# A change to a kernel

A Trainium2 kernel in raw Bass. Each change is traced through the code before it is run; then its result is given, and at the end why.

## The inputs

From the reference program:

~~~python
D_MODEL = 1024
BATCH = 1
SEQ = 256
DEPTH = 2
RET_HEADS = 4
RET_QK_DIM = 128
RET_V_DIM = 256
RET_CHUNK = 128
SB_HEADS = 8
SB_HEAD_DIM = 128
SB_BLOCK = 128
D_FF = 4 * D_MODEL
ROPE_BASE = 10000.0
NORM_EPS = 1e-6
GN_EPS = 1e-5
RET_QK = RET_HEADS * RET_QK_DIM
RET_V = RET_HEADS * RET_V_DIM
SB_W = SB_HEADS * SB_HEAD_DIM
IN_SIZES = (RET_QK, RET_QK, RET_V, RET_V, SB_W, SB_W, SB_W, D_MODEL, D_MODEL)
D_IN = RET_QK * 2 + RET_V * 2 + SB_W * 3 + D_MODEL * 2
DEPTH_2 = 1
D_MIX = D_MODEL
POOL_WINDOWS = (2, 4, 8, 16)
POOL_GROUPS = len(POOL_WINDOWS)
POOL_CH = 64
POOL_WIDTH = POOL_GROUPS * POOL_CH
MAX_WIN = max(POOL_WINDOWS)
HGRN_WIDTH = D_MIX - POOL_WIDTH
HGRN_HEAD_DIM = 128
HGRN_HEADS = HGRN_WIDTH // HGRN_HEAD_DIM
CHUNK = 64
D_FF_2 = 4 * D_MODEL
RMS_EPS = 1e-5
IN_WIDTH = POOL_WIDTH + 4 * HGRN_WIDTH
_drawn_inputs = setup_inputs
def setup_inputs(seed=0):
    out = dict(first_inputs(seed))
    for name, value in second_inputs(seed + 1).items():
        if name != "x":
            out[name + "_2"] = value
    return out
def setup_inputs(seed=0):
    import zlib
    import numpy as np
    out = dict(_drawn_inputs(seed))
    spreads = {}
    factors = {'hgrn_norm_g_2': 2.67}
    for name, (base, spread) in spreads.items():
        noise = np.random.default_rng([zlib.crc32(name.encode()), seed]).standard_normal(out[name].shape)
        drawn = base * np.exp(spread * noise) if base else spread * noise
        out[name] = __import__('jax').numpy.asarray(drawn.astype(out[name].dtype))
    for name, factor in factors.items():
        out[name] = (out[name] * factor).astype(out[name].dtype)
    return out
~~~

## The kernel

This version passes the check below. Parts that the changes do not touch are left out, as marked.

~~~python
import math
from contextlib import ExitStack
import numpy as np
import concourse.bass as bass
from concourse import mybir
F32 = mybir.dt.float32
F32R = mybir.dt.float32r
U32 = mybir.dt.uint32
U8 = mybir.dt.uint8
ALU = mybir.AluOpType
ACT = mybir.ActivationFunctionType
X_AXIS = mybir.AxisListType.X
P = 128
D = 1024
T = 256
# ... lines 16 to 19 left out
RET_H, SB_H, HG_H = 4, 8, 6
# ... lines 21 to 51 left out
    def count(self, more=0, per=1):
        v = self.fixed // per + more
        for reg, stride in self.terms:
            v = reg * (stride // per) + v
        return v
def constants():
# ... lines 58 to 70 left out
    before = (s < t).astype(f)
    mask = np.concatenate([before, np.ones((P, P), f), before], 1)
    mask = np.where(mask > 0, f(0.0), f(NEVER)).astype(f)
    later = (s > t).astype(f)
    square = np.stack([np.eye(P, dtype=f), np.full((P, P), 1.0 / T, f), later, np.ones((P, P), f)], 1)
    levels = np.zeros((P, TILES, MASKS), f)
    for n, m in enumerate(LEVELS[:MASKED]):
# ... lines 78 to 81 left out
    for g, w in enumerate(WINDOWS):
# ... lines 83 to 85 left out
def build(nc, x, w_in, p_ret, p_sb, w_out, w_up, w_down, g_mix, g_mlp, g_final, norm_mix_g_2, w_in_2, pool_w_2,
# ... lines 87 to 89 left out
    with ctx:
        SLAB = 207 * 1024
        slab = ctx.enter_context(nc.sbuf_tensor("slab", [P, SLAB], U8))
        ROW = 2048
        base = -(-slab_base(nc, SLAB) // ROW) * ROW
        at = [0]
        def place(name, shape, dtype, offset=None):
            size = int(np.prod(shape[1:])) * mybir.dt.size(dtype)
            if offset is None:
                offset = at[0]
                at[0] += -(-size // 32) * 32
            assert base + offset + size <= slab_base(nc, 0), name
            return nc.alloc_sbuf_tensor_at(name, shape, dtype, offset=base + offset)
        PIECE = 2048
        HALVES = slice(0, PIECE // 2), slice(PIECE // 2, PIECE)
        raw_at = at[0]
        raw = place("raw", [P, SLOTS, PIECE], F32)
        w_lo = place("w_lo", [P, SLOTS, PIECE], F32R, raw_at)
        w_hi = place("w_hi", [P, SLOTS, PIECE], F32R)
        xs = place("xs", [P, TILES, D], F32)
        hT = place("hT", [P, KT, 2 * T], F32R)
        gain = place("gain", [P, 2, D], F32)
        htok_at = at[0]
        htok = place("htok", [P, TILES, D], F32)
        gain_row_at = htok_at + D * 4
        carry = place("carry", [P, 2, 2, T], F32)
        gain_row = place("gain_row", [P, D], F32, gain_row_at)
        ones_row = place("ones_row", [P, P], F32, gain_row_at + D * 4)
        sumsq = place("sumsq", [P, 4], F32)
        wide_sums = place("wide_sums", [P, 4], F32)
        wide_scale = place("wide_scale", [P, 2], F32)
        row_sumsq = place("row_sumsq", [P, 2], F32)
        row_scale = place("row_scale", [P, 2], F32)
        row_bias = place("row_bias", [P, 2], F32)
        meansq = place("meansq", [P, 2], F32)
        rstd = place("rstd", [P, 2], F32)
        powers = place("powers", [P, 2], F32)
        rms_eps = place("rms_eps", [P, 1], F32)
        norm_eps = place("norm_eps", [P, 2], F32)
        gn_eps = place("gn_eps", [P, 1], F32)
        v_sums = place("v_sums", [P, 2 * TILES], F32)
        sq_r = place("sq_r", [P, 4, P], F32R, at[0])
        sq_c = place("sq_c", [P, 4, P], F32)
        ident, mean_w = (sq_c[:, i, :] for i in (0, 1))
        later, ones = sq_r[:, 2, :], sq_r[:, 3, :]
        rope_c = place("rope_c", [P, 2, T], F32)
        levels_c = place("levels_c", [P, TILES, MASKS], F32)
        hcol = place("hcol", [P, 8, HG_H], F32)
        pool_w = place("pool_w", [P, 2, P], F32)
        at[0] = -(-at[0] // ROW) * ROW
        mix_c_at = at[0]
        decay_c = place("decay_c", [P, RET_H, CAUSAL], F32)
        mask_c = place("mask_c", [P, CAUSAL], F32)
        at[0] = -(-at[0] // ROW) * ROW
        sb_at = at[0]
        sbqk = place("sbqk", [P, SB_H // 2, 4, T], F32)
        sbT = place("sbT", [P, SB_H, 2 * T], F32R, sb_at)
        sbv = place("sbv", [P, TILES, D], F32)
        ret_at = at[0]
        retqkv = place("retqkv", [P, RET_H, 4, T], F32)
        retT = place("retT", [P, RET_H * 2, 2 * T], F32R, ret_at)
        u_at = at[0]
        gr = place("gr", [P, KT, T], F32)
        squares_at = at[0]
        gates = place("gates", [P, 2, KT, T], F32)
        zs = place("zs", [P, 2, CAUSAL], F32, htok_at)
# ... lines 156 to 161 stand in the diff
        ry = place("ry", [P, 2, 2, T], F32)
        rest_hi = place("rest_hi", [P, 2, CAUSAL], F32R, at[0])
# ... lines 164 to 169 stand in the diff
        uT = place("uT", [P, 3, 2, 2 * T], F32R, u_at)
        us = place("us", [P, 2, T], F32, y_at)
        junk = place("junk", [P, 2, HALF], F32, y_at)
        usq = place("usq", [P, 2, T], F32, y_at + 2 * T * 4)
        wide = place("wide", [P, TILES, D], F32, squares_at)
        wide_sq = place("wide_sq", [P, TILES, D], F32, squares_at + TILES * D * 4)
        counts_c = place("counts_c", [P, 2, T], F32, htok_at)
        at[0] = mix_c_at
        hz = place("hz", [P, TILES, HG_H, P], F32)
        ho = place("ho", [P, HG_H, T], F32, mix_c_at)
        he_at = at[0]
        he = place("he", [P, TILES, HG_H, P], F32)
        hg = place("hg", [P, HG_H, T], F32, he_at)
        hk_at = at[0]
        hk = place("hk", [P, TILES, HG_H, P], F32)
        o_scale = place("o_scale", [P, HG_H, T], F32, hk_at)
        yT_at = at[0]
        k_ring = place("k_ring", [P, K_RING, TILES, HG_H, P], F32)
        yT = place("yT", [P, KT, 2 * T], F32R, yT_at)
        aside_raw = place("aside_raw", [P, PIECE], F32, yT_at)
        aside_lo = place("aside_lo", [P, PIECE], F32R, yT_at)
        aside_hi = place("aside_hi", [P, PIECE], F32R, yT_at + PIECE * 4)
        k_cross = place("k_cross", [P, HG_H, P], F32)
        hq_at = at[0]
        hq = place("hq", [P, TILES, HG_H, P], F32)
        o_square = place("o_square", [P, HG_H, T], F32, hq_at)
        qp = place("qp", [P, TILES, HG_H, P], F32)
        spans = [hz] + [place(f"span{m}", [P, TILES, HG_H, P // m], F32) for m in LEVELS[1:]]
        hv = place("hv", [P, TILES, HG_H * P], F32)
        st = place("st", [P, TILES, HG_H, P], F32)
        cross = place("cross", [P, HG_H, P], F32)
        htmp = place("htmp", [P, 2, T], F32)
        pads = place("pads", [P, 5, 2, PAD + T], F32)
        pmix = place("pmix", [P, 2, T], F32)
        LB_LOGIT, LB_EXP, LB, ONE_LESS, HNORM, PSCALE, LB_INV, LB_P = range(8)
        ps = ctx.enter_context(nc.psum_tensor("ps", [P, 8, HALF], F32))
        def sem(name):
            return ctx.enter_context(nc.semaphore(name))
        raw_in = [sem(f"raw_in{i}") for i in range(SLOTS)]
        hi_ready = sem("hi_ready")
        lo_ready = sem("lo_ready")
        piece_used = sem("piece_used")
        pair_act = sem("pair_act")
        pair_free = sem("pair_free")
        consts_in, decay_in, masks_in = sem("consts_in"), sem("decay_in"), sem("masks_in")
        x_in = [sem("x_in0"), sem("x_in1")]
        ident_in, row_in, row_spread, first_half = (sem(n) for n in ("ident_in", "row_in", "row_spread", "first_half"))
        gain_in = [sem("gain_in0"), sem("gain_in1")]
        small_set = sem("small_set")
        x_ready, row_gained = sem("x_ready"), sem("row_gained")
        sq_ready = sem("sq_ready")
        wide_ready, wide_sq_ready, wide_step = (sem(n) for n in ("wide_ready", "wide_sq_ready", "wide_step"))
        mean_ready = sem("mean_ready")
        rstd_ready, root_log, wide_bias, wide_log, wide_root = (
            sem(n) for n in ("rstd_ready", "root_log", "wide_bias", "wide_log", "wide_root"))
        h_ready = sem("h_ready")
        h_hi, h_lo, row_sq, row_mean, row_ready = (sem(n) for n in ("h_hi", "h_lo", "row_sq", "row_mean", "row_ready"))
        h_turned = sem("h_turned")
        out_full = sem("out_full")
        down_full = sem("down_full")
        z_full, z_masked, z_abs, sb_exp, softplus, log_beta, neg_log_rest = (
            sem(n) for n in ("z_full", "z_masked", "z_abs", "sb_exp", "softplus", "log_beta", "neg_log_rest"))
        after_full, log_weight, weight_exp, sb_out, sb_hi, sb_lo = (
            sem(n) for n in ("after_full", "log_weight", "weight_exp", "sb_out", "sb_hi", "sb_lo"))
        ret_summed, square_rounded = sem("ret_summed"), sem("square_rounded")
        rest_rounded, rest_split = sem("rest_rounded"), sem("rest_split")
        turned, rope_cos, rope_sin, rope_done = (sem(n) for n in ("turned", "rope_cos", "rope_sin", "rope_done"))
        v_summed, ret_scores, ret_decayed, ret_out, ret_squared, ret_var = (
            sem(n) for n in ("v_summed", "ret_scores", "ret_decayed", "ret_out", "ret_squared", "ret_var"))
        ret_log, ret_rstd, ret_normed, ret_gated, ret_hi, ret_lo = (
            sem(n) for n in ("ret_log", "ret_rstd", "ret_normed", "ret_gated", "ret_hi", "ret_lo"))
        gate_clamped, gate_exp, gate_soft, gate_max, gate_sig, gate_done = (
            sem(n) for n in ("gate_clamped", "gate_exp", "gate_soft", "gate_max", "gate_sig", "gate_done"))
        branch_a, branch_b, merged, merged_hi, merged_lo = (
            sem(n) for n in ("branch_a", "branch_b", "merged", "merged_hi", "merged_lo"))
        u_squared, u_hi, u_lo = (sem(n) for n in ("u_squared", "u_hi", "u_lo"))
        consts2_in, cols_in, pads_zero, pool_w_zero, pool_w_in = (
            sem(n) for n in ("consts2_in", "cols_in", "pads_zero", "pool_w_zero", "pool_w_in"))
        lb_step, pool_step, pool_full, pool_hi = (
            sem(n) for n in ("lb_step", "pool_step", "pool_full", "pool_hi"))
        f_clamped, f_exp, f_soft, f_sig, f_k, f_done, span_done = (
            sem(n) for n in ("f_clamped", "f_exp", "f_soft", "f_sig", "f_k", "f_done", "span_done"))
        silu_clamped, silu_exp, silu_soft, silu_sig, silu_done, g_scaled = (
            sem(n) for n in ("silu_clamped", "silu_exp", "silu_soft", "silu_sig", "silu_done", "g_scaled"))
        q_ready, k_even, k_odd, pairs_full, placed_dve, placed_act = (
            sem(n) for n in ("q_ready", "k_even", "k_odd", "pairs_full", "placed_dve", "placed_act"))
        o_full, o_copied, o_squared, o_mean, o_log, o_rstd, o_normed, o_gated, o_hi, y_lo = (
            sem(n) for n in ("o_full", "o_copied", "o_squared", "o_mean", "o_log", "o_rstd", "o_normed", "o_gated",
                             "o_hi", "y_lo"))
# ... lines 259 to 264 stand in the diff
                                           ("wout", 4))
                 for i in range(n)]
        MIXER[4:12] = [(name, i) for i in range(4) for name in ("sbq", "sbk")]
        assert len(MIXER) == MIX_PIECES
        def mixer_piece(k):
            return MIXER[k]
        def mixer_use(k):
            return sum(1 for name, i in MIXER[:k] if name not in ("sbv", "rv") or i % 2)
        def use_of(name, i, L):
            return Place(mixer_use(MIXER.index((name, i))), (L, LAYER_USES))
        BY_TILE = [(0, 0), (0, 1), (1, 0), (1, 1)]
        def token_bank(t, c):
            return 4 + 2 * t + c
        GATES = {"rg": 0, "ga": 4, "gb": 8, "psb": 12}
        GATE_OUT = [None] * 4 + [(0, i) for i in range(4)] + [(1, i) for i in range(4)]
        def gate_at(kind, i):
            return GATES[kind] + i
        def stages(k):
            todo = []
            for name, at_piece in (("sb_after", 9), ("sb_out", 11), ("sb_rest", 8), ("sb_logs", 7), ("sb_scores", 6)):
                for p in range(SB_H // 2):
                    if k == at_piece + 3 * p:
                        todo.append((name, p))
            if k in (18, 19):
                todo.append(("rotate", k - 18))
            for name, at_piece in (("ret_var", 26), ("ret_out", 24), ("ret_scores", 22)):
                for h in range(RET_H):
                    if k == at_piece + 2 * h:
                        todo.append((name, h))
            return todo
        def swapped(i):
            return gates[:, 0, 0:4, :] if i else ry[:, :, :, :].rearrange("p a e t -> p (a e) t")
        def ring_piece(k):
            assert k != 1
            return Place(DEPTH * LAYER_PIECES + k - (k > 1))
        def mixer2_piece(k):
            for name, n in (("f", 3), ("q", 3), ("pool", 1), ("v", 3), ("g", 3), ("wout", 4)):
                if k < n:
                    return name, k
# ... lines 304 to 317 left out
        def blocks(tile, m, later):
            start, to_other = (m, ROW_HEADS - m) if later else (0, ROW_HEADS + m)
            return strided(tile, start, (to_other, TILES), (2 * m, ROW_HEADS // (2 * m)), (1, m))
        def other(n, later):
            m = LEVELS[n]
            count = ROW_HEADS // m
            start, to_other = (1, count - 1) if later else (0, count + 1)
            v = strided(spans[n], start, (to_other, TILES), (2, count // 2), (1, 1))
            return v.to_broadcast([P, TILES, count // 2, m])
        def keys_from(n, later, half):
            m = LEVELS[n]
            if n:
                start, step = later * ROW_HEADS, m
            else:
                start, step = (ROW_HEADS, m - ROW_HEADS) if later else (0, ROW_HEADS + m)
            return strided(k_level(n), start + half * 2 * m, (4 * m, ROW_HEADS // (4 * m)), (step, 2), (1, m))
        def keys_to(n, later, half):
            m = LEVELS[n]
            start, step = (0, ROW_HEADS + m) if later == half else (ROW_HEADS, m - ROW_HEADS)
# ... lines 337 to 348 left out
        def _(sp):
# ... lines 350 to 361 left out
            def mlp_loads(piece, up, down, beside=None):
# ... lines 363 to 374 left out
                for j, source in enumerate((ups[14], ups[15], downs[13], downs[14], downs[15])):
# ... lines 376 to 385 left out
            sp.dma_start(sq_c[:, 0, :], square[:, 0]).then_inc(ident_in, 16)
            for L in range(DEPTH):
                for k in range(MIX_PIECES):
# ... lines 389 to 409 left out
                    if k == 3 and L == 0:
                        sp.dma_start(sq_c[:, 1:4, :], square[:, 1:4]).then_inc(masks_in, 16)
# ... lines 412 to 426 left out
                    if k == 16 and L == 1:
                        sp.wait_ge(pool_w_zero, 1)
                        for g in range(len(WINDOWS)):
                            lo = 64 * (g % 2)
                            sp.dma_start(pool_w[lo:lo + 64, g // 2, lo:lo + 64], pool_w_2[0, g]).then_inc(pool_w_in, 16)
# ... lines 432 to 459 left out
        def _(pe):
            def mm(o, lhsT, rhs, start, stop):
                return pe.matmul(o, lhsT, rhs, start=start, stop=stop)
# ... lines 463 to 466 left out
            def across(piece, use, moving):
# ... lines 468 to 470 left out
                for m in range(2):
                    for k in range(KT):
                        c = k * 256 + m * P
                        mm(ps[:, 2 * use.slot(2) + m, :], w_hi[:, s, c:c + P], moving[:, k, :], k == 0, False)
                pe.wait_ge(lo_ready, piece.count(1))
                for m in range(2):
                    for k in range(KT):
                        c = k * 256 + m * P
                        last = mm(ps[:, 2 * use.slot(2) + m, T:2 * T], w_lo[:, s, c:c + P], moving[:, k, 0:T], False,
                                  k == KT - 1)
                last.then_inc(piece_used, 1)
            def three(o, stationary, t, hi, lo, start, stop):
                a, b = stationary[:, t * P:(t + 1) * P], stationary[:, T + t * P:T + (t + 1) * P]
                mm(o, a, hi, start, False)
                mm(o, a, lo, False, False)
                return mm(o, b, hi, False, stop)
# ... lines 487 to 492 left out
            def hi_products(piece, use, t):
# ... lines 494 to 502 left out
                for m in range(2):
                    bank = ps[:, 2 * use.slot(2) + m, :].rearrange("p (s t) -> p s t", s=2)
                    for k in range(KT):
                        both = hT[:, k, :].rearrange("p (s t) -> p s t", s=2)
                        mm(bank[:, :, tokens], w[:, k * 256 + m * P:k * 256 + (m + 1) * P],
                           both[:, :, tokens], t == 0 and k == 0, False)
            def lo_products(piece, use):
# ... lines 510 to 515 left out
                for m in range(2):
                    bank = ps[:, 2 * use.slot(2) + m, T:2 * T]
                    for k in range(KT):
                        last = mm(bank, w[:, k * 256 + m * P:k * 256 + (m + 1) * P], hT[:, k, 0:T], False, k == KT - 1)
# ... lines 520 to 531 left out
            def down_products(piece, slot, t, c, first, last_one):
                hi, lo = split_ready(piece)
                for k in range(2):
                    w = slice(k * D + c * HALF, k * D + (c + 1) * HALF)
                    last = three(ps[:, 4 + 2 * t + c, :], uT[:, slot, k, :], t, hi[:, w], lo[:, w],
# ... lines 537 to 543 left out
            def mlp(n, stage, piece, use, then=None):
# ... lines 545 to 555 left out
                for t in range(TILES):
                    for j, slot in enumerate((1, 0, 2)):
# ... lines 558 to 568 left out
            def out_products(piece, i, t, moving):
                hi, lo = split_ready(piece)
                for k in range(4):
                    w = slice(k * HALF, (k + 1) * HALF)
                    last = three(ps[:, 4 + 2 * t + i % 2, :], moving[:, 4 * (i // 2) + k, :], t, hi[:, w], lo[:, w],
# ... lines 574 to 586 left out
            def causal(bank, lhs0, lhs1, rhs):
                mm(bank[:, 0:T], lhs0, rhs, True, True)
                return mm(bank[:, T:CAUSAL], lhs1, rhs[:, P:T], True, True)
            pe.wait_ge(small_set, 7)
            pe.wait_ge(row_in, 16)
            for c in range(2):
                mm(ps[:, 2 + c, :], ones_row[0:1, :], gain_row[0:1, c * HALF:(c + 1) * HALF], True, True).then_inc(row_spread, 1)
            pe.wait_ge(pool_w_zero, 1)
            for n in (2 * P, P):
                mm(ps[:, 1, 0:n], pool_w[:, 0, :], pool_w[:, :, :].rearrange("p b c -> p (b c)")[:, 0:n], True, True)
            pe.wait_ge(ident_in, 16)
            for L in range(DEPTH):
                mixer_norm = Place(0, (L, 2))
                if not L:
                    turn_tile(mixer_norm, 0, 0)
                    turn_tile(mixer_norm, 0, 1)
                    mm(ps[:, 1, 0:P], pool_w[:, 0, :], pool_w[:, 0, :], True, True)
                def stage(name, i):
                    pair, head = Place(i, (L, SB_H // 2)), Place(i, (L, RET_H))
# ... lines 606 to 610 left out
                        last.then_inc(z_full, 1)
                    elif name == "sb_after":
                        pe.wait_ge(rest_split, pair.count(1))
                        pe.wait_ge(square_rounded, 1)
                        if i:
                            pe.wait_ge(sb_lo, pair.count(0))
                        for j in range(2):
                            bank = ps[:, 6 + j, :]
                            hi, lo = rest_hi[:, j, :], rest_lo[:, j, :]
                            mm(bank[:, 0:CAUSAL], later, hi, True, False)
                            mm(bank[:, 0:CAUSAL], later, lo, False, False)
                            mm(bank[:, P:T], ones, hi[:, T:CAUSAL], False, False)
                            last = mm(bank[:, P:T], ones, lo[:, T:CAUSAL], False, True)
                        last.then_inc(after_full, 1)
                    elif name == "sb_out":
                        pe.wait_ge(weight_exp, pair.count(1))
                        pe.wait_ge(pair_free, use_of("sbv", 2 * (i // 2), L).count(3))
                        for j in range(2):
                            o = ps[:, 6, j * T:(j + 1) * T]
                            c = (2 * i + j) * P
                            mm(o, sbv[:, 0, c:c + P], wts[:, j, 0:T], True, False)
                            last = mm(o[:, P:T], sbv[:, 1, c:c + P], wts[:, j, T:CAUSAL], False, True)
                        last.then_inc(sb_out, 1)
                    elif name == "ret_scores":
                        pe.wait_ge(rope_done, Place(1, (L, 2)).count(1))
                        if i:
                            pe.wait_ge(ret_decayed, head.count(0))
                        k = retqkv[:, i, 1, :]
                        causal(ps[:, 4, :], k[:, 0:P], k[:, P:T], retqkv[:, i, 0, :]).then_inc(ret_scores, 1)
                    elif name == "ret_out":
                        pe.wait_ge(ret_decayed, head.count(1))
                        pe.wait_ge(ret_gated, head.count(0))
                        pe.wait_ge(ret_squared, head.count(0))
                        pe.wait_ge(pair_free, use_of("rv", 2 * (i // 2), L).count(3))
                        for e in range(2):
                            o = ps[:, 5, e * T:(e + 1) * T]
                            mm(o, retqkv[:, i, 2, e * P:(e + 1) * P], rs[:, 0:T], True, False)
                            last = mm(o[:, P:T], retqkv[:, i, 3, e * P:(e + 1) * P], rs[:, T:CAUSAL], False, True)
                        last.then_inc(ret_out, 1)
# ... lines 650 to 657 stand in the diff
                    use = Place(mixer_use(k), (L, LAYER_USES))
                    if kind in ("sbv", "rv"):
                        def products(j, t, half):
                            hi, lo = split_ready(piece + j)
                            row = i % 2 + j
                            for kk in (2 * half, 2 * half + 1):
                                w = slice(kk * HALF, (kk + 1) * HALF)
                                last = three(ps[:, 2 * use.slot(2) + t, :], hT[:, 4 * row + kk, :], t, hi[:, w], lo[:, w],
                                             row == 0 and kk == 0, row == 1 and kk == 3)
                            return last
                        def first_tile(j, between=None):
                            s, o = (piece + j).slot(SLOTS), ps[:, 2 * use.slot(2), :]
                            pe.wait_ge(h_hi, at_start + 1 + j)
                            for kk in range(4):
                                pe.wait_ge(hi_ready, (piece + j).count(0) * 2 + 1 + kk // 2)
                                mm(o, hT[:, 4 * j + kk, 0:P], w_hi[:, s, kk * HALF:(kk + 1) * HALF], (j, kk) == (0, 0), False)
                            pe.wait_ge(h_lo, at_start + 1 + j)
                            for kk in range(4):
                                mm(o, hT[:, 4 * j + kk, T:T + P], w_hi[:, s, kk * HALF:(kk + 1) * HALF], False, False)
                            if between:
                                between()
                            pe.wait_ge(lo_ready, (piece + j).count(1))
                            for kk in range(4):
                                mm(o, hT[:, 4 * j + kk, 0:P], w_lo[:, s, kk * HALF:(kk + 1) * HALF], False, (j, kk) == (1, 3))
                        if i % 2 == 0:
                            pe.wait_ge(pair_free, use.count(1))
                        if k == 0:
                            at_start = mixer_norm.count(0) * 4
                            def turn_second():
                                turn_tile(mixer_norm, 1, 0)
                                turn_tile(mixer_norm, 1, 1)
                            first_tile(0)
                            first_tile(1, turn_second)
                            pe.wait_ge(h_lo, at_start + 3)
                            products(0, 1, 0)
                            products(0, 1, 1).then_inc(piece_used, 1)
                            pe.wait_ge(h_lo, at_start + 4)
                            products(1, 1, 0)
# ... lines 696 to 724 left out
            def joined(piece, use, between):
                hi, lo = split_ready(piece)
                pe.wait_ge(pair_free, use.count(1))
                for m in range(2):
                    o = ps[:, 2 * use.slot(2) + m, 0:T]
                    for k in range(KT):
                        c = k * 256 + m * P
                        mm(o, hi[:, c:c + P], hT[:, k, 0:T], k == 0, False)
                        mm(o, hi[:, c:c + P], hT[:, k, T:2 * T], False, False)
                        last = mm(o, lo[:, c:c + P], hT[:, k, 0:T], False, k == KT - 1)
# ... lines 735 to 737 left out
            def pairs(kind, i):
                if kind == "diag":
                    pe.wait_ge(f_k, 2 * (i + 1))
                    pe.wait_ge(silu_done, i + 1)
                    for j in range(4):
                        h, t = 2 * i + j // 2, j % 2
                        last = mm(ps[:, 4 + i, j * P:(j + 1) * P], hk[:, t, h, :], hq[:, t, h, :], True, True)
                elif kind == "level":
# ... lines 746 to 754 left out
                    for h in range(HG_H if i else 0):
                        last = mm(o[:, h * P:(h + 1) * P].rearrange("p (t b m) -> p t b m", t=TILES, m=m),
                                  k_level(i)[:, 0, h, :], later_queries(i, h), True, True)
                    for j in range(0 if i else HG_H * TILES):
                        h, t = j // TILES, j % TILES
                        queries = qp[:, t, h, :].rearrange("p (b two) -> p b two", two=2)[:, :, 1 - t]
                        last = mm(o[:, j * CHUNK:(j + 1) * CHUNK], hk[:, t, h, :], queries, True, True)
                elif kind == "cross":
# ... lines 763 to 767 left out
                    for h in range(HG_H):
                        last = mm(o[:, h * P:(h + 1) * P], k_cross[:, h, :], qp[:, 1, h, :], True, True)
                last.then_inc(pairs_full, 1)
            def slot(n):
                for kind, i in PAIR_SLOTS.get(n, ()):
                    if kind == "out":
                        pe.wait_ge(placed_act, CROSS - MASKED + 1)
                        for r in range(DIAGS):
                            for j in range(2):
                                h = 2 * r + j
                                o, c = ps[:, 4 + r, j * T:(j + 1) * T], slice(h * P, (h + 1) * P)
                                mm(o[:, 0:P], hv[:, 0, c], st[:, 0, h, :], True, True)
                                mm(o[:, P:T], hv[:, 0, c], cross[:, h, :], True, False)
                                last = mm(o[:, P:T], hv[:, 1, c], st[:, 1, h, :], False, True)
                            last.then_inc(o_full, 1)
                    elif kind == "mean":
                        pe.wait_ge(pool_step, 9)
                        pe.wait_ge(pool_w_in, 16 * len(WINDOWS))
                        for b in range(2):
                            last = mm(ps[:, 7, b * T:(b + 1) * T], pool_w[:, b, :], pmix[:, b, :], True, True)
                        last.then_inc(pool_full, 1)
                        for r in range(DIAGS):
                            pe.wait_ge(o_copied, r + 1)
                            pe.wait_ge(o_squared, r + 1)
                            mm(ps[:, 4 + r, :], mean_w, o_square[:, 2 * r:2 * r + 2, :], True, True).then_inc(o_mean, 1)
                    else:
                        pairs(kind, i)
            for k in range(MIX2_PIECES):
                kind, i = mixer2_piece(k)
                piece, use = k != 1 and ring_piece(k), Place(use0 + k)
                if kind == "v":
                    hi, lo = split_ready(piece)
                    pe.wait_ge(pair_free, use.count(1))
                    for t in range(TILES):
                        if t == 1:
                            slot(2 * k)
                        for kk in range(KT):
                            w = slice(kk * 256, (kk + 1) * 256)
                            last = three(ps[:, 2 * use.slot(2) + t, 0:256], hT[:, kk, :], t, hi[:, w], lo[:, w],
# ... lines 807 to 820 left out
        def _(act):
# ... lines 822 to 895 left out
            for L in range(DEPTH):
# ... lines 897 to 920 left out
                def stage(name, i):
                    pair, head = Place(i, (L, SB_H // 2)), Place(i, (L, RET_H))
# ... lines 923 to 937 left out
                    elif name == "ret_out":
                        act.wait_ge(ret_out, head.count(1))
                        act.activation(rsq[:, :, :], ps[:, 5, :].rearrange("p (e t) -> p e t", e=2),
                                       ACT.Square).then_inc(ret_squared, 1)
                    elif name == "ret_var":
                        act.wait_ge(ret_var, head.count(1))
                        act.activation(rrstd[:, :], ps[:, 7, 0:T], ACT.Ln, bias=gn_eps[:, 0:1]).then_inc(ret_log, 1)
                        act.wait_ge(ret_log, head.count(1))
# ... lines 946 to 1073 left out
            def put(n):
# ... lines 1075 to 1083 left out
                for t in range(TILES):
                    for b in range(CHUNK // m):
                        rows, later = (slice(2 * m * b + m * n, 2 * m * b + m * n + m) for n in (t, 1 - t))
                        last = act.activation(st[rows, t, :, later], o[rows, :, t, m * b:m * (b + 1)], ACT.Copy)
# ... lines 1088 to 1167 left out
        def _(pool):
# ... lines 1169 to 1184 left out
            pool.memset(gn_eps[:, :], GN_EPS).then_inc(small_set, 1)
            pool.memset(norm_eps[:, 0:1], NORM_EPS).then_inc(small_set, 1)
            pool.memset(norm_eps[:, 1:2], RMS_EPS).then_inc(small_set, 1)
            pool.memset(ones_row[0:1, :], 1.0).then_inc(small_set, 1)
            pool.wait_ge(small_set, 7)
            pool.sem_inc(piece_used, SLOTS)
            pool.sem_inc(pair_free, 2)
            pool.sem_inc(h_ready, 8)
            pool.sem_inc(gain_in[0], 16)
            pool.sem_inc(row_gained, 4)
            pool.sem_inc(mean_ready, 2)
            for L in range(DEPTH):
                if L:
                    means(Place(L), NORM_EPS)
                else:
                    for t in range(TILES):
                        pool.wait_ge(x_in[t], 16)
                        pool.sem_inc(x_ready, 2)
                for k in range(MIX_PIECES):
                    kind, i = mixer_piece(k)
                    if k == 20 and L == 1:
                        lbs = [hcol[:, r, :] for r in (LB_LOGIT, LB_EXP, LB, ONE_LESS)]
                        pool.wait_ge(cols_in, 64)
                        pool.tensor_tensor(lbs[1], lbs[0], lbs[0], ALU.subtract).then_inc(lb_step, 1)
                        pool.wait_ge(lb_step, 3)
                        pool.tensor_tensor(hcol[:, LB_P, :], lbs[1], hcol[:, LB_INV, :], ALU.mult).then_inc(lb_step, 1)
                        pool.wait_ge(lb_step, 4)
                        pool.tensor_tensor(lbs[2], hcol[:, LB_P, :], hcol[:, LB_P, :], ALU.subtract).then_inc(lb_step, 1)
                        pool.wait_ge(lb_step, 5)
                        pool.tensor_scalar(lbs[3], lbs[2], -1.0, 1.0, ALU.mult, ALU.add).then_inc(lb_step, 1)
                    done = gate_at(kind, i) - 1 if kind in GATES else -1
                    if 0 <= done < RET_H:
                        pool.wait_ge(gate_sig, Place(done, (L, 12)).count(1))
                        g = gr[:, 2 * done:2 * done + 2, :]
                        pool.tensor_tensor(g, g, gtmp[done % 2][:, :, :], ALU.mult).then_inc(gate_done, 1)
                    for name, i in stages(k):
                        pair = Place(i, (L, SB_H // 2))
                        if name == "ret_out":
# ... lines 1223 to 1228 stand in the diff
                            v = retqkv[:, :, i, :]
                            pool.tensor_tensor(v, v, rope_c[:, 0:1, :].to_broadcast([P, RET_H, T]),
                                               ALU.mult).then_inc(rope_cos, 1)
                mlp(Place(0, (L, 1)), norm_eps[:, 0:1])
            first = DEPTH * LAYER_PIECES
            for t in range(TILES):
                c = slice(t, t + 1)
                pool.wait_ge(sq_ready, 8 + 2 * t + 1)
                pool.tensor_scalar(row_bias[:, c], sumsq[:, 2 * t:2 * t + 1], NORM_EPS, RMS_EPS,
                                   ALU.add, ALU.mult).then_inc(wide_step, 1)
                pool.wait_ge(wide_sq_ready, 2 * t + 1)
                pool.wait_ge(wide_step, 2 * t + 1)
                pool.tensor_tensor(row_bias[:, c], row_bias[:, c], wide_sums[:, 2 * t:2 * t + 1],
                                   ALU.add).then_inc(wide_step, 1)
                pool.wait_ge(sq_ready, 8 + 2 * (t + 1))
                pool.tensor_scalar(meansq[:, c], sumsq[:, 2 * t:2 * t + 1], sumsq[:, 2 * t + 1:2 * t + 2], NORM_EPS,
                                   ALU.add, ALU.add).then_inc(mean_ready, 1)
                pool.wait_ge(mean_ready, 4 + (t + 1))
                pool.tensor_tensor(rstd[:, c], meansq[:, c], powers[:, 0:1], ALU.pow).then_inc(rstd_ready, 1)
            pool.wait_ge(wide_sq_ready, 4)
            pool.memset(pads[:, :, :, 0:PAD], 0.0).then_inc(pads_zero, 1)
            mlp(Place(2), norm_eps[:, 1:2])
            means(Place(3), RMS_EPS)
        @block.vector
        def _(dve):
            def convert(piece, halves=(0, 1)):
                s = piece.slot(SLOTS)
                for n in halves:
                    half = HALVES[n]
                    dve.wait_ge(hi_ready, piece.count(0) * 2 + (n + 1))
                    last = dve.tensor_tensor(w_lo[:, s, half], raw[:, s, half], w_hi[:, s, half].bitcast(F32),
                                             ALU.subtract)
                if n:
                    last.then_inc(lo_ready, 1)
            def split_lo(o, hi, value):
                return dve.tensor_tensor(o, value, hi.bitcast(F32), ALU.subtract)
            def add_cross(use, o):
                dve.wait_ge(pair_act, use.count(1))
# ... lines 1267 to 1295 left out
            def mlp(n, h, stage, piece, use, more, aside=False):
# ... lines 1297 to 1343 left out
                if aside:
                    dve.wait_ge(aside_hi_ready, 1)
                    for half in HALVES:
                        last = dve.tensor_tensor(aside_lo[:, half], aside_raw[:, half], aside_hi[:, half].bitcast(F32),
                                                 ALU.subtract)
# ... lines 1349 to 1354 left out
            for L in range(DEPTH):
# ... lines 1356 to 1390 left out
                def stage(name, i):
                    pair, head = Place(i, (L, SB_H // 2)), Place(i, (L, RET_H))
# ... lines 1393 to 1400 left out
                    elif name == "sb_logs":
# ... lines 1402 to 1404 left out
                        dve.scalar_tensor_tensor(out=logw[:, :, :], in0=zs[:, :, :], scalar=0.0, in1=soft[:, :, :],
                                                 op0=ALU.min, op1=ALU.subtract).then_inc(log_beta, 1)
# ... lines 1407 to 1412 left out
                    elif name == "sb_after":
                        dve.wait_ge(after_full, pair.count(1))
                        dve.tensor_tensor(logw[:, :, :], logw[:, :, :], ps[:, 6:8, 0:CAUSAL],
                                          ALU.subtract).then_inc(log_weight, 1)
# ... lines 1417 to 1429 left out
                    elif name == "ret_scores":
                        dve.wait_ge(ret_scores, head.count(1))
                        dve.wait_ge(decay_in, 16)
                        dve.tensor_tensor(rs[:, :], ps[:, 4, 0:CAUSAL], decay_c[:, i, :], ALU.mult).then_inc(ret_decayed, 1)
                    elif name == "ret_out":
                        dve.wait_ge(ret_squared, head.count(1))
                        dve.wait_ge(gate_done, head.count(1))
                        dve.tensor_tensor(ry[:, i % 2, :, :], ps[:, 5, :].rearrange("p (e t) -> p e t", e=2),
                                          gr[:, 2 * i:2 * i + 2, :], ALU.mult).then_inc(ret_gated, 1)
                    elif name == "ret_var":
                        y = ry[:, i % 2, :, :]
                        dve.wait_ge(ret_rstd, head.count(1))
                        dve.wait_ge(ret_gated, head.count(1))
                        dve.tensor_tensor(y, y, rrstd[:, :].unsqueeze(1).to_broadcast([P, 2, T]), ALU.mult).then_inc(ret_normed, 1)
                        dve.wait_ge(ret_normed, head.count(1))
                        dve.tensor_copy(retT[:, 2 * i:2 * i + 2, 0:T], y).then_inc(ret_hi, 1)
                        dve.wait_ge(ret_hi, head.count(1))
# ... lines 1447 to 1455 left out
                for k in range(MIX_PIECES):
# ... lines 1457 to 1491 left out
                        elif kind == "psb" or i == 0:
                            dve.wait_ge(branch_b, Place((i - 1) % 4, (L, 4)).count(1))
                        else:
                            dve.wait_ge(merged_lo, Place(i - 1, (L, 4)).count(1))
                        if kind == "psb" and i == 3:
                            dve.wait_ge(gate_sig, Place(11, (L, 12)).count(1))
                        branch = gtmp[0][:, :, :]
                        add_cross(use, branch)
                        rows = slice(2 * i, 2 * i + 2)
                        part = Place(i, (L, 4))
                        dve.wait_ge(pair_free, use.count(3))
                        if kind == "psb":
                            dve.tensor_tensor(gates[:, 1, rows, :], gates[:, 1, rows, :], branch,
                                              ALU.mult).then_inc(branch_b, 1)
                        else:
                            dve.tensor_tensor(branch, gates[:, 0, rows, :], branch,
                                              ALU.mult).then_inc(branch_a, 1)
                            dve.wait_ge(branch_a, part.count(1))
                            dve.tensor_tensor(branch, gates[:, 1, rows, :], branch,
                                              ALU.add).then_inc(merged, 1)
                            dve.wait_ge(merged, part.count(1))
                            dve.tensor_copy(hT[:, rows, 0:T], branch).then_inc(merged_hi, 1)
                            dve.wait_ge(merged_hi, part.count(1))
                            split_lo(hT[:, rows, T:2 * T], hT[:, rows, 0:T], branch).then_inc(merged_lo, 1)
                    if kind in ("rg", "ga", "gb"):
                        n = gate_at(kind, i)
                        dve.wait_ge(pair_free, use.count(3))
                        if n >= 2:
                            dve.wait_ge(gate_sig, Place(n - 2, (L, 12)).count(1))
                        if 2 <= n < 6:
                            dve.wait_ge(gate_done, Place(n - 2, (L, RET_H)).count(1))
                        dve.tensor_scalar(gtmp[n % 2][:, :, :], gate_in(n), GATE_FLOOR, None, ALU.max).then_inc(gate_clamped, 1)
                        if n:
                            gate_larger(n - 1)
                    if k < MIX_PIECES - 2:
                        convert(piece + AHEAD)
                    if k == 20 and L == 1:
                        dve.wait_ge(lb_step, 2)
# ... lines 1530 to 1535 stand in the diff
                mlp(Place(1, (L, 2)), Place(1, (L, 2)), Place(0, (L, 1)), Place(MIX_PIECES, (L, LAYER_PIECES)),
                    Place(MIX_USES, (L, LAYER_USES)), True, L == 1)
            first, use0 = DEPTH * LAYER_PIECES, DEPTH * LAYER_USES
            dve.wait_ge(gain_in[0], 3 * 16)
            def wide_sum(t, c):
                q = quarter(t, c)
                down_sum(Place(3), Place(3), Place(1), Place(first - MLP_PIECES), t, c)
                dve.wait_ge(x_ready, 4 * 4 + (2 * t + c + 1))
                dve.tensor_tensor(wide[:, t, q], xs[:, t, q], gain[:, 0, q], ALU.mult).then_inc(wide_ready, 1)
            def wide_gained(t, c):
                q = quarter(t, c)
                dve.wait_ge(wide_ready, 2 * t + c + 1)
                dve.wait_ge(gain_in[1], 3 * 16)
                dve.tensor_tensor(htok[:, t, q], wide[:, t, q], gain[:, 1, q], ALU.mult).then_inc(row_gained, 1)
            def wide_rows(t):
                dve.wait_ge(wide_root, t + 1)
                for c in range(2):
                    q = quarter(t, c)
                    dve.wait_ge(row_gained, 8 + (2 * t + c + 1))
                    dve.tensor_scalar(htok[:, t, q], htok[:, t, q], wide_scale[:, t:t + 1], None,
                                      ALU.mult).then_inc(h_ready, 1)
            wide_sum(0, 0)
            wide_sum(0, 1)
            wide_gained(0, 0)
            wide_gained(0, 1)
            wide_rows(0)
            turned_lo(Place(4), 0, 0)
            turned_lo(Place(4), 0, 1)
            wide_sum(1, 0)
            wide_sum(1, 1)
            wide_gained(1, 0)
            wide_gained(1, 1)
            wide_rows(1)
            turned_lo(Place(4), 1, 0, -1)
            turned_lo(Place(4), 1, 1, -1)
            convert(ring_piece(2))
            def forget_in(i, use):
                z = hz[:, :, 2 * i:2 * i + 2, :]
                if i < 2:
# ... lines 1575 to 1676 left out
            def pool_means():
# ... lines 1678 to 1683 left out
                dve.tensor_tensor(pmix[:, :, :], pmix[:, :, :], pads[:, 0, :, PAD:],
                                  ALU.subtract).then_inc(pool_step, 1)
# ... lines 1686 to 1702 left out
            for k in range(MIX2_PIECES):
# ... lines 1704 to 1771 left out
                if k == 11:
                    dve.wait_ge(pool_hi, 2)
                    for b in range(2):
                        dve.scalar_tensor_tensor(out=yT[:, b, T:2 * T], in0=ps[:, 7, b * T:(b + 1) * T],
                                                 scalar=hcol[:, PSCALE, b:b + 1], in1=yT[:, b, 0:T].bitcast(F32),
                                                 op0=ALU.mult, op1=ALU.subtract).then_inc(y_lo, 1)
# ... lines 1778 to 1813 left out
~~~

## The check

Each version is built for the chip and then run in the instruction-level simulator with its race detector on. The run must end, and the outputs must be finite and agree with the reference within bounds. A version can fail by a data race, a semaphore race, a deadlock, NaN or inf, wrong values, a read of memory that it has not written, or a refusal by the build. The simulator fills memory that was never written with NaN and refuses most reads of bytes that still belong to an earlier tile. The race detector takes semaphore waits and drains, with what follows from them, as order. Queue order serves between TensorE's matmuls and transposes, except in the row-tile case below; on another engine it does not order a compute instruction's write after an earlier compute instruction's read, whatever the distance. It also counts as data races, when nothing orders them, two engines on one PSUM bank and 32-partition quadrant, reads included; two matmuls from different row tiles of one tiling mode into one bank and quadrant; and two Pool instructions in which different Q7 cores both read or both write the same 16 partitions, the cores being counted from each operand's start partition. A wait on an engine's compute instruction covers its earlier compute instructions. Most reads of SBUF or PSUM bytes last written under another tensor's name are refused, padding included.

## Change 1, to the kernel above

~~~diff
--- before.py
+++ after.py
@@ -156,6 +156,7 @@
         soft = place("soft", [P, 2, CAUSAL], F32, htok_at + 2 * CAUSAL * 4)
         logw_at = at[0]
         logw = place("logw", [P, 2, CAUSAL], F32)
+        var_hi, var_lo = (place(f"var_{n}", [P, T], F32R, at[0] + i * T * 4) for i, n in enumerate(("hi", "lo")))
         wts = place("wts", [P, 2, CAUSAL], F32)
         rs = place("rs", [P, CAUSAL], F32)
         y_at = at[0]
@@ -164,6 +165,7 @@
         rest_lo = place("rest_lo", [P, 2, CAUSAL], F32R, htok_at)
         rsq = place("rsq", [P, 2, T], F32)
         rrstd = place("rrstd", [P, T], F32)
+        mean_r = place("mean_r", [P, P], F32R)[:, :]
         gtmp = (place("gtmp", [P, 2, T], F32), place("gtmp_odd", [P, 2, T], F32, logw_at))
         squares_at += 2 * 2 * T * 4
         squares = place("squares", [P, D], F32, squares_at)
@@ -259,6 +261,7 @@
         aside_in, aside_hi_ready, aside_lo_ready, aside_used = (
             sem(n) for n in ("aside_in", "aside_hi_ready", "aside_lo_ready", "aside_used"))
         last_row, out_sent = sem("last_row"), sem("out_sent")
+        var_rounded, var_split = sem("var_rounded"), sem("var_split")
         block = ctx.enter_context(nc.Block())
         MIXER = [(name, i) for name, n in (("sbv", 4), ("sbq", 4), ("sbk", 4), ("rq", 2), ("rk", 2),
                                            ("rv", 4), ("rg", 4), ("ga", 4), ("gb", 4), ("psb", 4), ("pret", 4),
@@ -650,8 +653,10 @@
                     elif name == "ret_var":
                         if i == 0:
                             pe.wait_ge(sb_lo, Place(3, (L, 4)).count(1))
-                        pe.wait_ge(ret_summed, head.count(1))
-                        mm(ps[:, 7, 0:T], mean_w, rsq[:, 0, :], True, True).then_inc(ret_var, 1)
+                        pe.wait_ge(var_split, head.count(1))
+                        pe.wait_ge(square_rounded, 1)
+                        mm(ps[:, 7, 0:T], mean_r, var_hi[:, :], True, False)
+                        mm(ps[:, 7, 0:T], mean_r, var_lo[:, :], False, True).then_inc(ret_var, 1)
                 for k in range(MIX_PIECES):
                     kind, i = mixer_piece(k)
                     piece = Place(k, (L, LAYER_PIECES))
@@ -1223,6 +1228,13 @@
                             head = Place(i, (L, RET_H))
                             pool.wait_ge(ret_squared, head.count(1))
                             pool.tensor_tensor(rsq[:, 0, :], rsq[:, 0, :], rsq[:, 1, :], ALU.add).then_inc(ret_summed, 1)
+                            pool.wait_ge(ret_summed, head.count(1))
+                            if i:
+                                pool.wait_ge(ret_var, head.count(0))
+                            pool.tensor_copy(var_hi[:, :], rsq[:, 0, :]).then_inc(var_rounded, 1)
+                            pool.wait_ge(var_rounded, head.count(1))
+                            pool.tensor_tensor(var_lo[:, :], rsq[:, 0, :], var_hi[:, :].bitcast(F32),
+                                               ALU.subtract).then_inc(var_split, 1)
                         elif name == "rotate":
                             pool.wait_ge(turned, Place(i, (L, 2)).count(1))
                             pool.wait_ge(consts_in, 16)
@@ -1530,6 +1542,7 @@
                         dve.reciprocal(hcol[:, LB_INV, :], hcol[:, LB_EXP, :]).then_inc(lb_step, 1)
                     if k == 5 and not L:
                         dve.wait_ge(masks_in, 32)
+                        dve.tensor_copy(mean_r, mean_w)
                         dve.tensor_copy(sq_r[:, 2:4, :], sq_c[:, 2:4, :]).then_inc(square_rounded, 1)
                     for s in stages(k):
                         stage(*s)
~~~

### Trace

1. The hunks, in the diff's order.
- Hunk 1 places `var_hi` and `var_lo`, F32R [128, 256], at `at[0]` and `at[0] + 1024`, just before `wts`. `at[0]` does not move.
- Hunk 2 places `mean_r`, F32R [128, 128], 512 bytes, after `rrstd`. `gtmp` moves up by 512.
- Hunk 3 adds semaphores `var_rounded` and `var_split`.
- Hunk 4, TensorE `ret_var`: one F32 matmul becomes two F32R matmuls into `ps[:, 7, 0:T]`. The waits are now `var_split` and `square_rounded`.
- Hunk 5, Pool `ret_out`: after the sum, a rounding copy into `var_hi` and a subtract into `var_lo`.
- Hunk 6, Vector at `k == 5`, layer 0: `mean_r` is copied from `mean_w`.

2. Bytes under `var_hi` and `var_lo`. CAUSAL is 384, from `rhs[:, P:T]` filling `T:CAUSAL`, so `logw` and `wts` take 3072 bytes each. The new pair covers the first 2048 bytes of `wts`. Measured from the start of `gates`: `gates` 0..16384, `logw` ..19456, `wts` ..22528. `gtmp_odd` spans 16384..18432 and misses the pair. `wide_sq` spans 12288..20480, so it crosses `var_hi` as it already crossed `wts`. It is used only after the layers.

3. Can `wts` still be live when Pool writes `var_hi` in layer 0? `sb_out` runs at pieces 11, 14, 17 and 20, and `ret_out` starts at 24. Pool first passes `pool.wait_ge(ret_squared, head.count(1))`. That increment comes from the scalar engine after its wait on `ret_out`, which TensorE issues after the last `sb_out` matmuls. The Trainium skill's TensorE page says matmuls start and complete in program order, so every read of `wts` is finished. The writer of `wts` finished before `weight_exp`, on which those matmuls waited. Closed.

4. Can layer 1's write of `wts` meet `var_hi` or `var_lo` of layer 0? The line that writes `wts` is left out; TensorE waits on `weight_exp` for it. Layer 0's last `ret_var` is at k = 32. The scalar engine waits `ret_var` >= 4 there, which follows both matmuls and, through `var_split`, both Pool instructions. All layer 1 attention work follows the output and MLP of layer 0, hence that wait. TensorE reads `wts[:, j, 0:T]` and `T:CAUSAL`, all 384 columns, after a fresh `weight_exp` for each pair. The extent of that write is unseen, but nothing printed leaves columns 0..T to an older value. In the other direction, layer 1 rewrites `var_hi` and `var_lo` in full before reading them, so no foreign name remains.

5. Bytes of `mean_r`. From `y_at`: `ry` takes 4096, `rsq` 2048, `rrstd` 1024. `rest_hi` begins with `rsq` and is 2 * 384 * 4 = 3072 bytes long. Does it run into `mean_r`? 2048 + 1024 = 3072, so it ends exactly where `mean_r` begins. `junk` and `usq` end at `y_at + 4096`, and `uT` ends 4096 bytes into `gates`. The aside buffers lie at 18432..34816 from `mix_c_at`, whereas `mean_r` lies at 88576..89088. The tensors of the second mixer can reach that height, but the printed writes there, such as the subtract into `pmix`, follow the last layer. The layer 0 value therefore survives to layer 1.

6. Space. From `mix_c_at`: `decay_c` and `mask_c` round to 8192, `sbqk` 24576, `sbv` 32768, `retqkv` 49152, `gr` 57344, `gates` 73728, `logw` 76800, `wts` 79872, `rs` 81408, `ry` 85504, `rsq` and `rrstd` 88576, `mean_r` 89088, `gtmp` 91136. `SLOTS` and `MASKS` are left out. Taking four slots, the bytes before `mix_c_at` are 116320 plus `levels_c`. Rounded, that is 116736 or, for `levels_c` up to 2464 bytes, 118784. The larger gives 209920 of 211968, and rounding the base costs less than 2048, so it fits. The exact total cannot be formed, but the growth is 512 bytes.

7. `mean_r` initialisation. `masks_in` reaches 32 only with `sq_c[:, 1:4, :]` loaded, and Vector waits for it before `dve.tensor_copy(mean_r, mean_w)`. The next copy writes `sq_r[:, 2:4, :]`, not index 1, so `mean_w` keeps its name. The new copy has no increment. Is it covered? `square_rounded` is on the following Vector instruction, and a wait on it covers earlier ones; TensorE waits on it in `ret_var`. The value 1/256 is a power of two and loses nothing in F32R.

8. The Pool chain, head 0: `ret_squared` >= 1, sum, wait `ret_summed` >= 1, copy, wait `var_rounded` >= 1, subtract. Each read after write has its wait, and all operands start at partition 0, so each Q7 core handles its own 16 partitions. Head 2 of layer 0: waits are `ret_squared` >= 3, `ret_summed` >= 3, `ret_var` >= 2. The last covers the matmuls of head 1 and, behind `var_split`, Pool's own earlier read of `var_hi`. Head 3 of layer 1: `ret_var` >= 7. Head 0 of layer 1 has no `ret_var` wait, but `ret_squared` >= 5 follows TensorE's `ret_out`, queued after the last `ret_var` of layer 0.

9. Can the scalar engine overwrite `rsq` while Pool still reads it? At k = 26 `stages` yields `ret_var` 0 before `ret_out` 1. The scalar engine waits `ret_var` >= 1 before the next Square, and that increment follows `var_split` >= 1, hence both Pool reads. Closed for every head. After head 3 the scalar engine waits `ret_var` >= 4 in the same way, before `rest_hi` reuses the bytes in layer 1.

10. Deadlock. Pool at head 1 (k = 26) waits `ret_var` >= 1. TensorE issues `ret_var` 0 at k = 26 before `ret_out` 1, and needs `var_split` >= 1, produced by Pool at k = 24, besides `square_rounded` and `sb_lo`, which Vector raises at earlier pieces. The old wait on `ret_squared` >= 2 already implied that matmul. Gate products 0 to 3 are finished by k = 24, ahead of the stages, so `ret_gated` gains no dependency on the new wait.

11. PSUM bank 7. The first matmul has start True, stop False; the second False, True, over the same 256 columns. The skill's PSUM page makes this clear, overwrite, then add. Does a prior read of the bank remain open? `var_split` for head h follows Square h, queued behind the scalar engine's Ln of head h - 1, so that read is covered. The wait on `sb_lo` for head 0 is kept.

12. Legality and accuracy. Both matmul operands are F32R, as in `three`. Pool touches only SBUF. Its writes to F32R use the same forms Vector uses in `split_lo` and the mask copy. The Trainium skill does not say anything against Pool for them. High plus low parts keep nearly all of the F32 sum, and the weight is exact, so the variance moves negligibly. Each new semaphore has one incrementing engine, and with about 135 in all the total stays under the 256 on the core, of which some are reserved.

13. Weighing. No fault is found. The riskiest access is Pool's read of `rsq` against the next Square, closed by the scalar engine's `act.wait_ge(ret_var, head.count(1))` behind `pe.wait_ge(var_split, head.count(1))`. What remains open is the exact space total and the unprinted write of `wts`. The forecast is a pass.

Verdict before the run: it passes the check (chance of passing: 88 in 100).

### Result

The version passed the check. It also gave the right result on a Trainium2 chip.

## Why change 1 passed

A near version read memory that it had not written, or went out of bounds:

~~~text
RuntimeError: Attempt to read data for sbuf tensor sq_c_73 (id: 31) accessed memory that's potentially conflicting with
  - sq_r_72 (line 102, 
~~~

From that version to this one:

~~~diff
--- before.py
+++ after.py
@@ -132,5 +132,5 @@
         sq_c = place("sq_c", [P, 4, P], F32)
         ident, mean_w = (sq_c[:, i, :] for i in (0, 1))
-        mean_r, later, ones = (sq_r[:, i, :] for i in (1, 2, 3))
+        later, ones = sq_r[:, 2, :], sq_r[:, 3, :]
         rope_c = place("rope_c", [P, 2, T], F32)
         levels_c = place("levels_c", [P, TILES, MASKS], F32)
@@ -166,4 +166,5 @@
         rsq = place("rsq", [P, 2, T], F32)
         rrstd = place("rrstd", [P, T], F32)
+        mean_r = place("mean_r", [P, P], F32R)[:, :]
         gtmp = (place("gtmp", [P, 2, T], F32), place("gtmp_odd", [P, 2, T], F32, logw_at))
         squares_at += 2 * 2 * T * 4
@@ -1542,5 +1543,6 @@
                     if k == 5 and not L:
                         dve.wait_ge(masks_in, 32)
-                        dve.tensor_copy(sq_r[:, 1:4, :], sq_c[:, 1:4, :]).then_inc(square_rounded, 1)
+                        dve.tensor_copy(mean_r, mean_w)
+                        dve.tensor_copy(sq_r[:, 2:4, :], sq_c[:, 2:4, :]).then_inc(square_rounded, 1)
                     for s in stages(k):
                         stage(*s)
~~~

`sq_r` and `sq_c` are both [128, 4, 128] with 4-byte elements, and `sq_r` is placed at `at[0]` just before `sq_c` takes the same offset. Each index is therefore the same 512 bytes under two names. The easiest break is to round `mean_w`, which is `sq_c[:, 1, :]`, in place while an F32 reader of it remains: `mm(ps[:, 4 + r, :], mean_w, o_square[:, 2 * r:2 * r + 2, :], True, True)` in the second mixer.

The near version did that with `sq_r[:, 1:4, :]`. Its message names a read of `sq_c_73` that meets `sq_r_72`. The reader is likely that matmul, since the message does not name the instruction. The deciding rule comes from the check: most reads of bytes last written under another tensor's name are refused.

Here `mean_r = place("mean_r", [P, P], F32R)[:, :]` has 512 bytes outside `sq_c`, and the in-place copy is narrowed to `sq_r[:, 2:4, :]`, so index 1 stays `sq_c`. The mean copy has no increment, but `square_rounded` sits on the next Vector instruction, and by the check a wait covers an engine's earlier ones. The bytes last: `rest_hi` is 3072 bytes from the start of `rsq`, and `rsq` plus `rrstd` is 2048 + 1024 = 3072, so it stops where `mean_r` begins.

The trace in hindsight. The forecast was right. Step 7 decided it: it saw that the next copy does not write index 1, so `mean_w` keeps its name. It did not name the later F32 reader that makes this matter. Step 5 closed the lifetime of the new bytes, and steps 8 and 9 the reuse of `var_hi` and `rsq`. Step 4 rested on the left-out write of `wts`, and step 6 on a guess of four slots and on `levels_c` of at most 2464 bytes. The pass settles that the space sufficed and, in the simulator, that the unprinted write of `wts` left no foreign name to be read. The right result on the chip also covers Pool's F32R writes in step 12.

To carry over. When a constant is rounded in place under a second tensor name, look for every remaining reader of the old name, later phases included. If one remains, check that the rounded copy has its own bytes and that the in-place copy's slice leaves that index out.
